# A change to a kernel

A Trainium2 kernel in raw Bass. Each change is traced through the code before it is run; then its result is given, and at the end why.

## The inputs

From the reference program:

~~~python
D_MODEL = 1024
BATCH = 1
SEQ = 512
DEPTH = 1
DEC_BATCH = 1
DEC_SEQ = 512
PAST_LEN = 128
D_POOL = 512
POOL_WINDOWS = (2, 4, 8, 16)
N_POOL_GROUPS = len(POOL_WINDOWS)
POOL_GROUP = D_POOL // N_POOL_GROUPS
D_HYENA = 512
HYENA_ORDER = 2
SHORT_CONV = 3
FILTER_EMB = 33
FILTER_HIDDEN = 64
DECAY_TARGET = 1e-2
FAST_DECAY_PCT = 0.3
SLOW_DECAY_PCT = 1.5
N_BRANCH = 2
D_IN = D_POOL + (HYENA_ORDER + 1) * D_HYENA + N_BRANCH * D_MODEL
PEER_HEADS = 8
PEER_NKEYS = 128
PEER_EXPERTS = PEER_NKEYS * PEER_NKEYS
PEER_DQ = 256
PEER_DHALF = PEER_DQ // 2
PEER_TOPK = 16
TOKEN_BLOCK = 128
EPS = 1e-6
kernel_name = "pool_hyena_peer_gated_encoder"
_drawn_inputs = setup_inputs
def setup_inputs(seed: int = 0) -> dict:
    key = jax.random.key(seed)
    ks = jax.random.split(key, 26)
    f32 = jnp.float32
    nrm = lambda k, shape, scale: jax.random.normal(k, shape, f32) * scale
    L_ = DEPTH
    return {
        "x_prompt": nrm(ks[0], (BATCH, SEQ, D_MODEL), 1.0),
        "x_sample": nrm(ks[1], (DEC_BATCH, DEC_SEQ, D_MODEL), 1.0),
        "norm1_g": 1.0 + nrm(ks[2], (L_, D_MODEL), 0.05),
        "w_in": nrm(ks[3], (L_, D_MODEL, D_IN), D_MODEL ** -0.5),
        "pool_w": nrm(ks[4], (L_, N_POOL_GROUPS, POOL_GROUP, POOL_GROUP), POOL_GROUP ** -0.5),
        "pool_scale": 1.0 + nrm(ks[5], (L_, D_POOL), 0.1),
        "conv_w": nrm(ks[6], (L_, SHORT_CONV, (HYENA_ORDER + 1) * D_HYENA), SHORT_CONV ** -0.5),
        "conv_b": nrm(ks[7], (L_, (HYENA_ORDER + 1) * D_HYENA), 0.01),
        "filt_w1": nrm(ks[8], (L_, FILTER_EMB, FILTER_HIDDEN), FILTER_EMB ** -0.5),
        "filt_b1": nrm(ks[9], (L_, FILTER_HIDDEN), 0.1),
        "filt_f1": 1.0 + nrm(ks[10], (L_, FILTER_HIDDEN), 0.1),
        "filt_w2": nrm(ks[11], (L_, FILTER_HIDDEN, FILTER_HIDDEN), FILTER_HIDDEN ** -0.5),
        "filt_b2": nrm(ks[12], (L_, FILTER_HIDDEN), 0.1),
        "filt_f2": 1.0 + nrm(ks[13], (L_, FILTER_HIDDEN), 0.1),
        "filt_w3": nrm(ks[14], (L_, FILTER_HIDDEN, 2 * D_HYENA), 0.04 * FILTER_HIDDEN ** -0.5),
        "hyena_bias": nrm(ks[15], (L_, D_HYENA), 1.0),
        "w_pool_out": nrm(ks[16], (L_, D_POOL, D_MODEL), D_POOL ** -0.5),
        "w_hyena_out": nrm(ks[17], (L_, D_HYENA, D_MODEL), D_HYENA ** -0.5),
        "w_o": nrm(ks[18], (L_, D_MODEL, D_MODEL), D_MODEL ** -0.5),
        "norm2_g": 1.0 + nrm(ks[19], (L_, D_MODEL), 0.05),
        "peer_wq": nrm(ks[20], (L_, D_MODEL, PEER_HEADS * PEER_DQ), D_MODEL ** -0.5),
        "peer_keys": nrm(ks[21], (L_, PEER_HEADS, 2, PEER_NKEYS, PEER_DHALF), PEER_DHALF ** -0.5),
        "peer_u": nrm(ks[22], (L_, PEER_EXPERTS, D_MODEL), D_MODEL ** -0.5),
        "peer_v": nrm(ks[23], (L_, PEER_EXPERTS, D_MODEL), PEER_TOPK ** -0.5),
        "normf_g": 1.0 + nrm(ks[24], (D_MODEL,), 0.05),
    }
def setup_inputs(seed=0):
    import zlib
    import numpy as np
    out = dict(_drawn_inputs(seed))
    spreads = {}
    factors = {'conv_b': 4.427, 'filt_b1': 3.514, 'filt_f1': 5.539, 'filt_b2': 3.551, 'filt_f2': 6.09}
    for name, (base, spread) in spreads.items():
        noise = np.random.default_rng([zlib.crc32(name.encode()), seed]).standard_normal(out[name].shape)
        drawn = base * np.exp(spread * noise) if base else spread * noise
        out[name] = __import__('jax').numpy.asarray(drawn.astype(out[name].dtype))
    for name, factor in factors.items():
        out[name] = (out[name] * factor).astype(out[name].dtype)
    return out
~~~

## The kernel

This version passes the check below. Parts that the changes do not touch are left out, as marked.

~~~python
from contextlib import ExitStack
import concourse.bass as bass
import numpy as np
from concourse import mybir
F32 = mybir.dt.float32
F32R = mybir.dt.float32r
U32 = mybir.dt.uint32
ALU = mybir.AluOpType
ACT = mybir.ActivationFunctionType
X = mybir.AxisListType.X
P = 128
D = 1024
KD = D // P
NSEQ = 2
L = 512
T = NSEQ * L
TT = T // P
LT = L // P
# ... lines 19 to 22 left out
N_FFT = 2 * L
# ... lines 24 to 34 left out
    def __init__(self, eng, sem, base=0, start=0):
        self.eng, self.sem, self.base, self.start, self.n = eng, sem, base, start, 0
# ... lines 37 to 51 left out
    def sem(self, name):
        self.held.append(self.nc.semaphore(name))
        self.sems.append(self.held[-1].__enter__())
        return self.sems[-1]
# ... lines 56 to 63 left out
def products(pe, out, w_hi, w_lo, m_hi, m_lo, first, last):
    pe.matmul(out, w_lo, m_hi, start=first, stop=False)
# ... lines 66 to 68 left out
DENSE = (2, 3, 4)
# ... lines 70 to 89 left out
def route_head(W, K, dve, s, scores, h):
# ... lines 91 to 93 left out
    yield
# ... lines 95 to 98 left out
    yield
# ... lines 100 to 102 left out
    yield
# ... lines 104 to 108 left out
    yield
# ... lines 110 to 112 left out
    yield
# ... lines 114 to 116 left out
    yield
    s.settle()
    s.did(dve.max(best[:, 8:16], W.pairs_rest))
    yield
    s.settle()
    s.did(dve.max_index(best_at[:, 8:16], best[:, 8:16], W.pairs_rest))
    yield
    s.settle()
def ranks(R, K, dve, s, lead):
# ... lines 126 to 129 left out
    yield
    s.settle()
    s.did(dve.tensor_copy(R.rank[:], R.rank_u[:]))
    yield
    s.settle()
def chosen_keys(R, dve, s, work, key, half, ready=None):
    hs, n = slice(4 * half, 4 * half + 4), 4 * TOPK
# ... lines 137 to 141 left out
    yield
# ... lines 143 to 146 left out
    yield
    s.settle()
    if ready:
        dve.wait_ge(*ready)
    for p in range(2):
        s.did(dve.tensor_reduce(key[:, p, half * n:half * n + n], pick[p].rearrange("p h r a -> p (h r) a"), X, ALU.add))
    yield
    s.settle()
def in_turn(*parts):
    parts = list(parts)
    while parts:
        for part in list(parts):
            try:
                next(part)
            except StopIteration:
                parts.remove(part)
        yield
# ... lines 164 to 169 left out
        return ap.rearrange("p (a b) -> p a b", a=shape[0])
    if len(shape) == 3:
        return ap.rearrange("p (a b c) -> p a b c", a=shape[0], b=shape[1])
    return ap
KB = 256
DFT_ORDER = (0, 4, 1, 5, 2, 6, 3, 7)
class Walk:
    def __init__(self, gen):
        self.gen, self.done, self.at = gen, 0, next(gen)
    def step(self):
        self.at, self.done = next(self.gen, None), self.done + 1
    def upto(self, now):
        while self.at is not None and self.at <= now:
            self.step()
class Small:
    def __init__(self, m, tag):
        self.ident = m.sb(f"{tag}_ident", [P, P])
# ... lines 187 to 198 stand in the diff
        self.xn, self.w_raw = cut(self.hand, 0, KD, L), [cut(self.hand, (16 + 4 * r) * KB, D) for r in range(3)]
        self.x_in, self.landed = [m.sem(f"next_x{t}") for t in range(LT)], [m.sem(f"next_w{r}") for r in range(3)]
class Pre:
    PASSES = 2
    COST = {"t1": 0.6, "z": 5.6, "a": 5.6, "x": 5.6, "mix": 1.0, "zt": 0.6, "f": 3.5, "i": 27.5, "n": 0.6, "ga": 5.6, "gb": 5.6,
            "o": 5.6, "r": 2.8, "t2": 0.6, "q": 5.6, "s": 1.4}
    def __init__(self, m, dram, tag, seq, split, units, banks, ring, small, given=None):
        self.dram, self.tag, self.seq, self.split, self.units = dram, tag, seq, split, units
        self.banks, self.ring, self.small = banks, ring, small
        self.ready = ("t1", 0) not in units
        self.late_x = units.index(("i", 0)) < units.index(("x", 0))
        self.kf = self.kf0 = None
        sem = lambda n: m.sem(f"{tag}_{n}")
        self.given, self.gain_in = given, sem("gain_in")
        self.x_in = given.x_in if given else [sem(f"x_in{t}") for t in range(LT)]
        self.squared, self.ms, self.root, self.inv = ([sem(f"{n}{w}") if w == 1 or not self.ready else None for w in range(3)] for n in (
            "squared", "ms", "root", "inv"))
        self.normed_done, self.turned, self.turn_hi, self.turn_done = ([sem(f"{n}{w}") if w == 1 or not self.ready else None for w in range(3)] for n in (
            "normed_done", "turned", "turn_hi", "turn_done"))
        self.xt_out = sem("xt_out")
        if not self.ready:
# ... lines 220 to 240 left out
        for kind, n in units:
# ... lines 242 to 247 left out
            used = {"o": 2, "i": 4}.get(kind, 4 if kind == "r" and n % KD == 0 else 0 if kind == "r" else 1)
# ... lines 249 to 253 left out
        for kind, n in units:
            used = {"o": 2, "i": 4}.get(kind, 4 if kind == "r" and n % KD == 0 else 0 if kind == "r" else 1)
# ... lines 256 to 261 left out
        self.bank_of, self.before, self.guest, taken = [], [], {}, []
# ... lines 263 to 275 left out
    def read_by(self, job):
        kind, n, u = self.owner[job]
        if kind in ("t1", "t2"):
# ... lines 279 to 285 left out
        if kind == "a":
            return self.a_in, n + 1
        if kind == "mix":
            return self.mix_done, n + 1
        if kind == "zt":
            return self.zt_done, n + 1
        if kind == "f":
            return self.f_read, n // 2 + 1
        if kind == "i":
            return self.y_added, u + 1
        if kind == "ga":
            return self.sig_done, 2 * n + 1
        if kind == "gb":
            return self.sig_done, 2 * n + 2
        if kind == "o":
            return self.gm, 2 * n + u + 1
        if kind == "r":
            return self.added, n // KD * 4 + u + 1
# ... lines 304 to 309 stand in the diff
        return self.banks[self.bank_of[self.job[kind, n] + u]]
    def free(self, pe, kind, n, u=0):
        before = self.before[self.job[kind, n] + u]
        if before is not None:
            pe.wait_ge(*before)
    def sync(self, sp):
        d, R = self.dram, self.ring
# ... lines 317 to 322 stand in the diff
        ci = 0
        for kind, n in self.units:
            yield (self.begin if kind in ("i", "t2") or (kind, n) == ("r", 0) else self.end)[kind, n]
            if (kind, n) in self.at_w:
                wi = self.at_w[kind, n]
                if wi + R < len(self.weights):
                    sp.wait_ge(self.w_used, wi + 1)
                    self.load_weight(sp, wi + R)
            if (kind, n) == ("t1", 2 * LT - 1):
                sp.wait_ge(self.normed_done[0], LT)
                for tt in range(LT):
                    sp.dma_start(self.x[:, tt], d["x"][self.seq + 1][:, tt]).then_inc(self.next_in[tt], 16)
            if (kind, n) == ("z", 2 * CT - 1) and not self.ready:
                sp.wait_ge(self.turned[2], 2 * LT)
            if (kind, n) == ("a", 0) and not self.ready:
                sp.wait_ge(self.turn_done[2], 2 * LT)
                sp.dma_start(d["xn1"].rearrange("p t d -> p (t d)"), self.x.rearrange("p t d -> p (t d)")).then_inc(self.next_out, 16)
            if (kind, n) == ("z", 2 * CT - 1) or kind in ("f", "i"):
                while ci < {"z": 4, "f": n + 5, "i": len(self.consts)}[kind]:
                    self.load_const(sp, ci)
                    ci += 1
                if self.kf is not None and kind != "i" and (kind == "z" or n % 2 == 0 and n < 6):
                    self.load_spectrum(sp, 0 if kind == "z" else n // 2 + 1)
            if kind == "a":
                if n:
                    sp.wait_ge(self.pooled_done, n)
                else:
                    sp.wait_ge(self.z_done, CT)
# ... lines 351 to 357 stand in the diff
            if kind == "t2" and n % 2 == 0:
                tt = n // 2
                sp.wait_ge(self.normed_done[1], tt + 1)
                at = (self.seq * LT + tt) * D
                if tt in self.stored:
                    sp.dma_start(d["xn2"][:, at:at + D], self.normed[tt % 2]).then_inc(self.n_out[tt % 2], 16)
                if tt == LT - 1:
                    sp.dma_start(self.keys, d["keys"]).then_inc(self.keys_in, 16)
                if tt == LT - 1:
                    if self.ready:
                        sp.wait_ge(self.turn_done[1], 2 * LT)
                        sp.dma_start(d["xt"][:, ND - 1].rearrange("p (k q) -> p k q", k=KD), self.xn_hi[:, :, 0:P]
                                     ).then_inc(self.xt_out, 16)
                    else:
                        sp.wait_ge(self.xt_done, 2 * (ND - 1))
                        sp.dma_start(d["xt"][:, 0:ND - 1].rearrange("p n d -> p (n d)"),
                                     self.x_t.rearrange("p n k q -> p (n k q)")).then_inc(self.xt_out, 16)
                    sp.dma_start(d["h"][:, self.seq * LT * D:(self.seq + 1) * LT * D],
# ... lines 376 to 380 left out
    def drain(self, sp):
        sp.wait_ge(self.h_out, 16)
        sp.wait_ge(self.xt_out, 16)
        if not self.ready:
# ... lines 385 to 388 left out
    def load_weight(self, sp, wi):
        kind, n = self.weights[wi]
        d = self.dram
        src = {"z": lambda: d["w_in"][(X1_T, V_T)[n % 2] + n // 2], "a": lambda: d["w_in"][A_T + n],
               "x": lambda: d["w_in"][X0_T + n], "ga": lambda: d["w_in"][GA_T + n], "gb": lambda: d["w_in"][GB_T + n],
               "o": lambda: d["w_out"][n], "r": lambda: d["w_o"][n % KD], "q": lambda: d["wq"][n]}[kind]()
        sp.dma_start(self.w_raw[wi % self.ring], src).then_inc(self.landed[wi % self.ring], 16)
    def first_loads(self, sp):
        d = self.dram
        for tt in range(LT):
            sp.dma_start(self.next.xn[:, :, tt * P:(tt + 1) * P],
                         d["xn1"][:, tt].rearrange("p (k q) -> p k q", k=KD)).then_inc(self.next.x_in[tt], 16)
        for r, tile in enumerate((X1_T, V_T, X1_T + 1)):
            sp.dma_start(self.next.w_raw[r], d["w_in"][tile]).then_inc(self.next.landed[r], 16)
    def load_const(self, sp, ci):
        if ci >= 4:
            sp.wait_ge(self.c_used, ci - 3)
        kind, n = self.consts[ci]
        if kind == "f":
            col = 4 * (n % 2) + n // 2
            src, dst = self.dram["dft"][:, :, col * P:(col + 1) * P], self.c_ring[ci % 4].rearrange("p (c q) -> p c q", c=LT)
        else:
            src, dst = self.dram["idft"][:, n], self.c_ring[ci % 4]
        sp.dma_start(dst, src).then_inc(self.c_in[ci % 4], 16)
    def load_spectrum(self, sp, kt):
        if kt >= 2:
            sp.wait_ge(self.f_read, kt - 1)
        for part in range(2):
            sp.dma_start(self.kf[kt % 2][:, part], self.dram["kf"][4 * part + kt]).then_inc(self.k_in[kt % 2], 16)
        if kt == 0:
            sp.dma_start(self.kf0, self.dram["kf"][8]).then_inc(self.k_in[0], 16)
    def load_residual(self, sp):
        sp.wait_ge(self.mx, KD)
        for tt in range(LT):
# ... lines 423 to 431 stand in the diff
                self.free(pe, kind, n)
                for k in range(4):
                    last = pe.transpose(self.bank(kind, n)[:, k * P:(k + 1) * P],
                                        self.normed[tt % 2][:, (4 * half + k) * P:(4 * half + k + 1) * P], S.ident[:])
                last.then_inc(self.turned[w], 1)
            elif kind in ("z", "a", "x", "ga", "gb", "q"):
                wi, w = self.at_w[kind, n], int(kind == "q")
                if w or not self.ready:
                    pe.wait_ge(self.turn_done[w], 2 * LT)
                else:
                    for tt in range(LT):
                        pe.wait_ge(self.x_in[tt], 16)
                self.weight_ready(pe, wi)
                self.free(pe, kind, n)
                for k in range(KD):
                    last = self.multiply(pe, self.bank(kind, n)[:], wi, k, (self.xn_hi, self.xn_lo), k, k == 0, k == KD - 1)
                last.then_inc(self.w_used, 1)
            elif kind == "zt":
                pe.wait_ge(self.z_done, CT)
                self.free(pe, kind, n)
                for c in range(CT):
                    last = pe.transpose(self.bank(kind, n)[:, c * P:(c + 1) * P], self.z[:, c, n * P:(n + 1) * P], S.ident[:])
                last.then_inc(self.zt_turned, 1)
            elif kind == "f":
# ... lines 456 to 463 left out
            elif kind == "i":
# ... lines 465 to 474 left out
            elif kind == "mix":
                pe.wait_ge(self.pooled_done, n + 1)
                self.free(pe, kind, n)
                pe.matmul(self.bank(kind, n)[:], S.pool_w[:, n], self.pooled, start=True, stop=True).then_inc(self.mixed, 1)
            elif kind == "o":
# ... lines 480 to 490 left out
            elif kind == "r":
                wi, k, p = self.at_w[kind, n], n % KD, n // KD
                pe.wait_ge(self.mx, k + 1)
                self.weight_ready(pe, wi)
                for u in range(4):
                    if k == 0:
                        self.free(pe, kind, n, u)
                    tt, cols = 2 * p + u // 2, slice(u % 2 * 512, u % 2 * 512 + 512)
                    out = self.bank(kind, p * KD, u)[:]
                    rows = slice(tt * P, (tt + 1) * P)
                    r = wi % self.ring
                    last = pe.matmul(out, self.mix[:, k, rows], self.w_raw[r][:, cols], start=k == 0, stop=k == KD - 1)
                last.then_inc(self.w_used, 1)
            elif kind == "s":
# ... lines 505 to 507 left out
                for tt in range(LT):
                    rows = slice(tt * P, (tt + 1) * P)
# ... lines 510 to 517 left out
    def multiply(self, pe, out, wi, at, moving, k, first, last):
        r, c = wi % self.ring, slice(at * P, (at + 1) * P)
        if wi in self.lows_of:
            return products(pe, out, self.w_hi_sb[r][:, c], self.w_lo_sb[r][:, c], moving[0][:, k], moving[1][:, k], first, last)
        return pe.matmul(out, self.w_raw[r][:, c], moving[0][:, k], start=first, stop=last)
    def scalar(self, act):
        S = self.small
        def split_weight(wi):
            r = wi % self.ring
            act.wait_ge(self.landed[r], 16 * (wi // self.ring + 1))
            if wi >= self.ring:
                act.wait_ge(self.w_used, wi - self.ring + 1)
            act.activation(self.w_hi_sb[r], self.w_raw[r], ACT.Copy).then_inc(self.w_hi, 1)
        def squares(w, tt):
            if w != 1:
                act.wait_ge((self.x_in, None, self.next_in)[w][tt], 16)
                src = self.x[:, tt]
            else:
                act.wait_ge(self.added, 2 * tt + 2)
                src = self.h[:, tt]
# ... lines 538 to 548 stand in the diff
                squares(0, tt)
            roots(0)
        for kind, n in self.units:
            if kind == "t1" and n == 0 and self.split:
# ... lines 553 to 561 stand in the diff
                act.wait_ge(self.turned[2], n + 1)
                act.activation(self.x[:, tt].rearrange("p (k t) -> p k t", k=KD)[:, 4 * half:4 * half + 4],
                               self.bank(kind, n)[:].rearrange("p (k t) -> p k t", k=4), ACT.Copy).then_inc(self.turn_done[2], 1)
            elif kind in ("t1", "t2"):
                w, tt, half = int(kind == "t2"), n // 2, n % 2
                act.wait_ge(self.turned[w], n + 1)
                dst = self.xn_hi[:, 4 * half:4 * half + 4, tt * P:(tt + 1) * P]
                src = self.bank(kind, n)[:].rearrange("p (k t) -> p k t", k=4)
                tile = self.seq * LT + tt
                if w and tile in DENSE and not self.ready:
                    d = DENSE.index(tile)
                    act.activation(self.x_t[:, d, 4 * half:4 * half + 4], src, ACT.Copy).then_inc(self.xt_done, 1)
                act.activation(dst, src, ACT.Copy).then_inc((self.turn_hi if self.split else self.turn_done)[w], 1)
            elif kind in ("z", "x"):
                c, col = self.conv_no(kind, n), (n // 2 + (X1_T, V_T)[n % 2] if kind == "z" else n + X0_T) - X0_T
                act.wait_ge(self.w_used, self.at_w[kind, n] + 1)
                if kind == "z" and n >= 2:
                    act.wait_ge(self.z_done, n // 2)
                if kind == "x" and not self.ready:
# ... lines 581 to 583 left out
                act.activation((self.uc[n % 2] if kind == "z" else self.uc0[n % len(self.uc0)]), self.bank(kind, n)[:],
                               ACT.Identity, bias=S.conv_b[:, col:col + 1], scale=S.conv_w[:, 1, col:col + 1]).then_inc(self.mid, 1)
            elif kind == "a":
                act.wait_ge(self.w_used, self.at_w[kind, n] + 1)
                if n:
                    act.wait_ge(self.pooled_done, n)
                else:
                    act.wait_ge(self.zeroed, 1)
                act.activation(self.a_pad[:, PAD:PAD + L], self.bank(kind, n)[:], ACT.Copy).then_inc(self.a_in, 1)
            elif kind == "mix":
                act.wait_ge(self.mixed, n + 1)
                act.activation(self.brp[:, n], self.bank(kind, n)[:], ACT.Copy,
                               scale=S.pool_scale[:, n:n + 1]).then_inc(self.mix_done, 1)
            elif kind == "zt":
                act.wait_ge(self.zt_turned, n + 1)
                act.activation(self.zt[:, n], self.bank(kind, n)[:], ACT.Copy).then_inc(self.zt_done, 1)
            elif kind in ("ga", "gb"):
                b = int(kind == "gb")
                act.wait_ge(self.w_used, self.at_w[kind, n] + 1)
# ... lines 603 to 613 stand in the diff
                    act.wait_ge(self.scored, n - 1)
                act.activation(self.q[n % 2], self.bank(kind, n)[:], ACT.Copy).then_inc(self.q_done, 1)
            elif kind == "s":
                self.collect(act, n)
            if (kind, n) in self.at_w and self.at_w[kind, n] + self.ring in self.lows_of:
                split_weight(self.at_w[kind, n] + self.ring)
    def collect(self, act, n):
        i = n // 2
        act.wait_ge(self.scored, n + 1)
        if n == 0:
            act.wait_ge(self.h_out, 16)
        if i >= 2:
            act.wait_ge(self.s_out[i % 2], 16 * (i // 2))
            act.wait_ge(self.routed_here, i - 1)
        src, dst = self.bank("s", n)[:].rearrange("p (t k) -> p t k", t=LT), self.sc[i % 2][:, :, n % 2]
        act.activation(dst, src, ACT.Copy).then_inc(self.s_read, 1)
# ... lines 630 to 642 stand in the diff
                dve.wait_ge(self.turned[0], 2 * LT)
            if tt >= 2:
                dve.wait_ge(self.turned[w], 2 * (tt - 1))
                if w == 1 and tt - 2 in self.stored:
                    dve.wait_ge(self.n_out[tt % 2], 16)
# ... lines 648 to 654 stand in the diff
            normalise(0, 0)
            normalise(0, 1)
        for kind, n in self.units:
            yield self.end[kind, n] + 0.8
            if kind == "n" and n % 2 and n // 2 + 2 < LT:
                normalise(2, n // 2 + 2)
            if kind in ("t1", "t2"):
                w, tt, half = int(kind == "t2"), n // 2, n % 2
                if self.split:
                    dve.wait_ge(self.turn_hi[w], n + 1)
                    at = slice(4 * half, 4 * half + 4), slice(tt * P, (tt + 1) * P)
                    dve.tensor_tensor(self.xn_lo[:, at[0], at[1]], self.bank(kind, n)[:].rearrange("p (k t) -> p k t", k=4),
                                      f32(self.xn_hi[:, at[0], at[1]]), ALU.subtract).then_inc(self.turn_done[w], 1)
                if half and tt + 2 < LT:
                    normalise(w, tt + 2)
# ... lines 670 to 675 stand in the diff
                                               in1=uc[:, 1:L], op0=ALU.mult, op1=ALU.add))
                s.settle()
                dve.scalar_tensor_tensor(out=uc[:, 0:L - 1], in0=ps[:, 1:L], scalar=w[:, 2, col:col + 1],
                                         in1=uc[:, 0:L - 1], op0=ALU.mult, op1=ALU.add).then_inc(self.conv, 1)
# ... lines 680 to 686 stand in the diff
                if kind == "x" and self.late_x:
                    self.hyena_out(dve, n)
            elif kind == "a":
                self.pool(dve, s, n)
            elif kind == "f" and n % 2:
                kt = n // 2
                re, im = self.bank(kind, n - 1), self.bank(kind, n)
                if self.kf is not None:
                    dve.wait_ge(self.k_in[kt % 2], 16 * (2 * (kt // 2 + 1) + (kt % 2 == 0)))
                    k_re, k_im, k_0 = self.kf[kt % 2][:, 0], self.kf[kt % 2][:, 1], self.kf0
                else:
                    dve.wait_ge(self.kf_done, 1)
                    k_re, k_im, k_0 = self.k_sb[:, kt], self.k_sb[:, 4 + kt], self.k_sb[:, 8]
                dve.wait_ge(self.c_used, self.consts.index((kind, n)) + 1)
                if kt:
                    dve.wait_ge(self.y_done, 2 * kt)
                dve.tensor_tensor(self.prods[0], re[:], k_re, ALU.mult)
# ... lines 704 to 709 left out
            elif kind == "i":
                dve.wait_ge(self.c_used, len(self.consts))
                for c in range(CT):
                    dve.scalar_tensor_tensor(out=self.z[:, c], in0=self.z[:, c], scalar=S.bias[:, c:c + 1],
                                             in1=self.bank(kind, n, c)[:], op0=ALU.mult, op1=ALU.add).then_inc(self.y_added, 1)
                    if not self.late_x:
                        self.hyena_out(dve, c)
            elif kind == "o":
                for b in range(2):
                    dve.wait_ge(self.sig_done, 2 * n + b + 1)
                    if b == 0:
                        dve.wait_ge(self.w_used, self.at_w[kind, n] + 1)
                    dve.tensor_tensor(self.sig[n % len(self.sig)][b], self.sig[n % len(self.sig)][b], self.bank(kind, n, b)[:],
                                      ALU.mult).then_inc(self.gm, 1)
                dve.wait_ge(self.gm, 2 * n + 2)
                dve.tensor_tensor(self.mix[:, n], self.sig[n % len(self.sig)][0], self.sig[n % len(self.sig)][1], ALU.add).then_inc(self.mx, 1)
            elif kind == "r" and n % KD == KD - 1:
                p = n // KD
                dve.wait_ge(self.w_used, self.at_w[kind, n] + 1)
                for u in range(4):
                    tt, cols = 2 * p + u // 2, slice(u % 2 * 512, u % 2 * 512 + 512)
                    if u % 2 == 0:
# ... lines 732 to 739 stand in the diff
        dve.wait_ge(self.conv, self.conv_no("x", j) + 1)
        dve.wait_ge(self.y_added, j + 1)
        dve.tensor_tensor(self.z[:, j], self.z[:, j], self.uc0[j % len(self.uc0)], ALU.mult).then_inc(self.yb, 1)
    def pool(self, dve, s, j):
        w, W = WINDOWS[j], L + 2 * PAD
        dve.wait_ge(self.a_in, j + 1)
        src, width, n = self.a_pad, 1, 0
        while width < w:
            span = W - 2 * width + 1
            s.did(dve.tensor_tensor(self.sums[n][:, 0:span], src[:, 0:span], src[:, width:width + span], ALU.add))
            s.settle()
            src, width, n = self.sums[n], 2 * width, 1 - n
        dve.wait_ge(self.cnt_in, 16 * (j + 1))
        if j:
            dve.wait_ge(self.mixed, j)
        s.did(dve.tensor_tensor(self.pooled, src[:, PAD - w // 2:PAD - w // 2 + L], self.inv_cnt, ALU.mult))
        s.settle()
# ... lines 757 to 764 left out
class Filters:
    def __init__(self, m, dram, arena, at, spread, cols, banks):
        self.dram, self.cols, self.banks = dram, cols, banks
# ... lines 768 to 779 left out
        sem = lambda n: m.sem(f"flt_{n}")
# ... lines 781 to 786 left out
    def load_first(self, sp):
        for dst, name in ((self.pos, "filt_pos"), (self.w1, "filt_w1"), (self.w2, "filt_w2"), (self.w3, "filt_w3"),
                          (self.vec, "filt_vec")):
            sp.dma_start(dst, self.dram[name]).then_inc(self.small_in, 16)
# ... lines 791 to 854 left out
        dve.tensor_tensor(self.even, self.fwd, self.bwd, ALU.add).then_inc(self.even_done, 1)
        dve.wait_ge(self.even_done, 1)
        dve.tensor_tensor(self.fwd, self.fwd, self.bwd, ALU.subtract).then_inc(self.even_done, 1)
    def keep_spec(self, dve, s, n):
        dve.wait_ge(self.spec_done, n + 1)
        src = self.banks[n % 2]
        if n < 8:
            dve.tensor_copy(self.k_sb[:, n], src[:]).then_inc(self.spec_read, 1)
        else:
            dve.wait_ge(self.spec_read, 8)
            s.did(dve.tensor_copy(self.k_sb[:, 8], self.k_sb[:, 0]))
            s.settle()
            s.did(dve.tensor_copy(self.k_sb[0:1, 8], src[0:1, :]))
            s.did(dve.memset(self.k_sb[0:1, 4], 0.0))
            s.settle()
            dve.sem_inc(self.kf_done, 1)
def units_of(ready):
    late_x = ready
# ... lines 873 to 880 stand in the diff
    rest += [("t2", n) for n in range(2 * LT)] + [("q", 0), ("q", 1)]
    for n in range(2, 2 * H):
        rest += [("s", n - 2), ("q", n)]
    rest += [("s", 2 * H - 2), ("s", 2 * H - 1)]
    return first + (dft + pools if late_x else pools + dft) + rest
def first_sequence(nc, dram, R, small, handed):
    with ExitStack() as ctx:
        m = Mem(nc, ctx)
        ctx.callback(m.release)
        arena, exact = m.sb("arena0", [P, 90 * KB]), m.sb("exact0", [P, 64 * KB], F32R)
        ss, rstd = m.sb("ss0", [P, 3 * LT]), m.sb("rstd0", [P, 3 * LT])
        banks = [m.ps(f"pre_ps{b}", [P, 512]) for b in range(6)]
        at = lambda kb, *shape: cut(arena, int(kb * KB), *shape)
        hand = handed.hand
        flt = Filters(m, dram, arena, 66 * KB, hand, [cut(hand, (24 + 2 * b) * KB, LT, P) for b in range(2)],
                      [m.ps(f"flt_ps{b}", [P, 512]) for b in range(2)])
        units = units_of(False)
        p = Pre(m, dram, "p0", 0, ("z", "a", "x", "ga", "gb", "q"), units, banks, 4, small)
        p.next = handed
        p.gain, p.ss, p.rstd, p.x_t = at(62, D), ss, rstd, at(40, ND - 1, KD, P)
        p.xn_hi, p.xn_lo = cut(exact, 0, KD, L), cut(exact, 16 * KB, KD, L)
# ... lines 902 to 905 left out
        p.uc0, p.brp = [at(16 + 2 * j, L) for j in range(CT)], at(24, CT, L)
        p.z, p.uc = at(40, CT, L), [at(48 + 2 * b, L) for b in range(2)]
        p.a_pad, p.sums = at(52, L + 2 * PAD), [at(54.0625 + 2.0625 * b, L + 2 * PAD) for b in range(2)]
        p.sq, p.sq_next, p.pooled, p.inv_cnt = at(48, D), at(54.0625, D), at(58.1875, L), at(50, L)
        p.c_ring = [at(32 + 2 * b, L) for b in range(4)]
        p.prods = [at(52 + 2 * b, L) for b in range(4)]
        p.sig = [[at(52 + 4 * n + 2 * b, L) for b in range(2)] for n in range(2)]
        p.h = at(16, LT, D)
        p.k_sb, p.kf_done = flt.k_sb, flt.kf_done
        p.y, p.zt = cut(hand, 0, KD, L), cut(hand, 16 * KB, LT, L)
        p.mix = at(66, KD, L)
        p.keys, p.q, p.sc = at(48, 2 * H, NK), [at(56 + 2 * b, L) for b in range(2)], [at(60 + 4 * b, LT, 2, NK) for b in range(2)]
        rooms = [Room(at(kb, 6 * NK)) for kb in (70, 73)]
        iota_in, steps, steps_r = m.sem("iota_in"), m.sem("s0_steps"), [m.sem(f"s0_steps_r{n}") for n in range(2)]
        block = ctx.enter_context(nc.Block())
        TAPS = {("z", 1): (0, 1), ("z", 2): (2, 3), ("z", 3): (4, 5), ("z", 4): (6, 7)}
        SPEC = {("z", 6): (0, 1), ("z", 7): (2, 3), ("a", 0): (4, 5), ("a", 1): (6, 7), ("a", 2): (8,)}
# ... lines 923 to 930 stand in the diff
            sp.dma_start(R.iota[:], dram["iota"]).then_inc(iota_in, 16)
            for unit in units:
                next(pre, None)
                for n in AHEAD.get(unit, ()):
                    flt.load_col(sp, n)
                if unit == ("x", 3):
                    flt.store(sp)
                if unit == ("t2", 2 * LT - 1):
                    sp.wait_ge(p.y_added, CT)
                    sp.wait_ge(p.next_out, 16)
                    p.first_loads(sp)
            p.drain(sp)
            sp.wait_ge(flt.kf_out, 16)
        @block.gpsimd
        def _(pool):
            pool.memset(p.a_pad, 0.0).then_inc(p.zeroed, 1)
            p.lows(pool)
        @block.tensor
        def _(pe):
            flt.net(pe, 0)
            pre = p.tensor(pe)
            next(pre)
            for unit in units:
                next(pre, None)
# ... lines 955 to 961 left out
        def _(act):
            pre = p.scalar(act)
            next(pre)
            next(pre)
            flt.sin(act, 0)
            for unit in units:
                next(pre, None)
# ... lines 969 to 971 left out
        def _(dve):
# ... lines 973 to 980 left out
            pre = p.vector(dve)
            next(pre)
            next(pre)
            for unit in units:
                if unit == ("o", 0):
                    dve.wait_ge(flt.kf_out, 16)
                next(pre, None)
# ... lines 988 to 1006 left out
def second_and_experts(nc, dram, R, small, handed, out):
# ... lines 1008 to 1017 left out
    SOFT = tuple(range(TT))
# ... lines 1019 to 1051 left out
    with ExitStack() as ctx:
# ... lines 1053 to 1060 left out
        ident = small.ident
# ... lines 1062 to 1079 left out
        x_t = place(16, KD, TD)
# ... lines 1081 to 1093 left out
        p = Pre(m, dram, "p1", 1, (), units, [wide[0], wide[1], job_ps[0], job_ps[1], gate_ps], 3, small, handed)
# ... lines 1095 to 1106 left out
        p.mix = at(48, KD, L)
# ... lines 1108 to 1131 left out
        added, ms, root, inv, normed, stored, cleared, pre_gone = (m.sem(f"e_{n}") for n in (
            "added", "ms", "root", "inv", "normed", "stored", "cleared", "pre_gone"))
        order, unit, held = [], 0, ()
        for n in range(CHUNK_AT[EARLY]):
            while unit < len(units) and p.begin[units[unit]] <= tick_of(n, LAG, ROWS) * US:
# ... lines 1137 to 1139 left out
                if kind == "r" and i % KD in (0, KD - 1):
                    held = () if i % KD else tuple(jobs)
# ... lines 1142 to 1154 left out
        def _(sp):
# ... lines 1156 to 1171 left out
            def load_dense(kind, j):
# ... lines 1173 to 1176 left out
                elif kind == 1:
# ... lines 1178 to 1188 left out
            pre = Walk(p.sync(sp))
# ... lines 1190 to 1194 left out
            for n in range(END):
                pre.upto(tick_of(n, LAG, ROWS) * US)
# ... lines 1197 to 1200 left out
                if n == LAST + 3:
                    assert pre.at is None
# ... lines 1203 to 1215 left out
                if n == LAST + 12:
                    sp.wait_ge(p.routed_here, H)
                    for d in range(ND):
                        sp.dma_start(x_t[:, :, d * P:(d + 1) * P], dram["xt"][:, d].rearrange("p (k q) -> p k q", k=KD)
# ... lines 1220 to 1274 left out
        def _(pe):
# ... lines 1276 to 1279 left out
            def turn_rows(g):
# ... lines 1281 to 1284 left out
                pe.transpose(row_ps, row_f[:], ident[:]).then_inc(rows_turned, 1)
            def turn_selection(d, e):
# ... lines 1287 to 1290 left out
                for a in range(2):
                    pe.transpose(tr_ps[:, a * P:(a + 1) * P], key[:, a], ident[:])
                pe.transpose(tr_ps[:, 2 * P:3 * P], gate_d[:].rearrange("p h r -> p (h r)"), ident[:]).then_inc(sel_turned, 1)
            def gates(c, u):
# ... lines 1295 to 1301 left out
                elif c == EARLY:
# ... lines 1303 to 1310 left out
            def product(j):
# ... lines 1312 to 1317 left out
                for k in range(KD):
                    last = pe.matmul(wide[j % 2][:, 0:TD], uw[j % NW][:, k * P:(k + 1) * P], x_t[:, k],
                                     start=k == 0, stop=k == KD - 1)
# ... lines 1321 to 1336 left out
            def turn_act(g):
# ... lines 1338 to 1340 left out
                pe.transpose(act_ps, act_e[:], ident[:]).then_inc(act_turned, 1)
# ... lines 1342 to 1356 left out
            pre = Walk(p.tensor(pe))
            jd, jq = 0, 0
            for n in range(END):
                pre.upto(tick_of(n, LAG, ROWS) * US)
# ... lines 1361 to 1386 left out
        def _(act):
# ... lines 1388 to 1423 left out
            def evict(c, u):
                k = c // 4
                act.wait_ge(hot_used, 2 * c + u + 1)
                if c % 4 == 0 and u == 0:
# ... lines 1428 to 1430 left out
                    elif ON_STAGE[k]:
# ... lines 1432 to 1452 left out
            def rms_root(n):
                act.wait_ge(ms, n + 1)
                act.activation(ss[:, n:n + 1], ss[:, n:n + 1], ACT.Sqrt).then_inc(root, 1)
            pre = Walk(p.scalar(act))
            jg = 0
            for n in range(END):
# ... lines 1459 to 1462 left out
                pre.upto(tick_of(n, LAG, ROWS) * US)
# ... lines 1464 to 1489 left out
        def _(dve):
            s = Steps(dve, steps)
            r = [Steps(dve, sem) for sem in (steps_r0, steps_r1)]
            def chosen(e):
# ... lines 1494 to 1496 left out
                ready = (sel_turned, DENSE.index(SOFT[e - 1]) + 1) if e and SOFT[e - 1] in DENSE else None
                yield from ranks(R, R.ranked[e % 2], dve, r[0], lead)
                for half in range(2):
                    yield from chosen_keys(R, dve, r[0], prod, key, half, ready)
# ... lines 1501 to 1587 left out
            def mean_square(n, src):
# ... lines 1589 to 1591 left out
                dve.tensor_scalar(ss[:, n:n + 1], ss[:, n:n + 1], 1.0 / D, EPS, ALU.mult, ALU.add).then_inc(ms, 1)
            def normalise(n, o):
                dve.wait_ge(root, n + 1)
                dve.reciprocal(ss[:, n:n + 1], ss[:, n:n + 1]).then_inc(inv, 1)
                dve.wait_ge(inv, n + 1)
# ... lines 1597 to 1599 left out
            def route_here(i):
                dve.wait_ge(p.s_read, 2 * i + 2)
                yield from in_turn(*(route_head(rooms[b], R.ranked[SOFT.index(tile) % 2], dve, r[b],
                                                p.sc[i % 2][:, tile - LT], i) for b, tile in enumerate(HERE)))
                dve.sem_inc(p.routed_here, 1)
            def route_tile(q):
                e = SOFT.index(ROUTED[q][0])
                for hd in range(H):
                    k = q * H + hd
                    dve.wait_ge(sc_in[k % NSC], 16 * (k // NSC + 1))
                    yield from route_head(rooms[1], R.ranked[e % 2], dve, r[1], sc[k % NSC], hd)
                    dve.sem_inc(scored, 1)
                yield from chosen(e)
            for _ in chosen(0):
                pass
            routes = [(first, pace, route_tile(q)) for q, (tile, first, pace) in enumerate(ROUTED)]
            routes += [(first, pace, chosen(e)) for e, (first, pace) in CHOSEN.items()]
            here = []
            def route_on(n, half):
                for first, pace, steps_of in routes:
                    if n >= first:
                        for _ in range((pace + half) // 2):
                            next(steps_of, None)
                for _ in range(2):
                    while here and next(here[0], "end") == "end":
                        here.pop(0)
            pre = Walk(p.vector(dve))
            jw, js = 0, 0
            for n in range(END):
                while pre.at is not None and pre.at <= tick_of(n, LAG, ROWS) * US:
                    pre.step()
                    kind, u = units[pre.done - 2] if pre.done >= 2 else ("", 0)
                    if kind == "s" and u % 2:
                        here.append(route_here(u // 2))
                if n == LAST + 1:
                    for steps_of in here:
                        for _ in steps_of:
                            pass
                    here.clear()
# ... lines 1639 to 1677 left out
def program(nc, dram, out):
    with ExitStack() as r_ctx:
        m = Mem(nc, r_ctx, "right")
        r_ctx.callback(m.release)
        R, small, handed = Routing(m), Small(m, "s"), Handed(m)
        first_sequence(nc, dram, R, small, handed)
        second_and_experts(nc, dram, R, small, handed, out)
def constants():
# ... lines 1686 to 1697 left out
    inv = fwd.T * (2.0 / N_FFT)
    inv[0] /= 2
    inv[L] /= 2
    n = np.arange(L)
    cnt = np.stack([np.minimum(n + w // 2, L) - np.maximum(n - w // 2, 0) for w in WINDOWS])
    def tiles(a):
        return a.reshape(-1, P, a.shape[-1]).transpose(1, 0, 2)
    f = lambda a: np.ascontiguousarray(a, dtype=np.float32)
    return {"filt_pos": f(pos), "decay": f(tiles(decay)), "dft": f(tiles(fwd)), "idft": f(tiles(inv)),
            "inv_cnt": f(1.0 / cnt), "ident": f(np.eye(P)), "iota": f(np.tile(np.arange(P), (P, 1)))}
def layouts(a):
# ... lines 1709 to 1713 left out
    conv = a["conv_w"][0]
    out = {
# ... lines 1716 to 1718 left out
        "w_o": a["w_o"][0].reshape(KD, P, D), "wq": stationary(a["peer_wq"][0]).reshape(-1, P, D),
        "pool_w": a["pool_w"][0].transpose(1, 0, 2), "pool_scale": cols(a["pool_scale"][0]),
        "conv_w": conv.reshape(3, -1, P).transpose(2, 0, 1), "conv_b": cols(a["conv_b"][0]),
# ... lines 1722 to 1726 left out
        "peer_ut": a["peer_u"][0].reshape(P, NK, KD, P).transpose(0, 3, 2, 1).reshape(P, P, D),
# ... lines 1728 to 1731 left out
def assemble(nc, arrays):
    dram = {n: nc.dram_tensor(f"in_{n}", v.shape, F32, kind="ExternalInput").ap() for n, v in arrays.items()}
    dram["x"] = (dram["x0"], dram["x1"])
    for n, shape in SCRATCH.items():
        dram[n] = nc.dram_tensor(f"tmp_{n}", shape, F32, kind="Internal").ap()
# ... lines 1737 to 1747 left out
~~~

## The check

Each version is built for the chip and then run in the instruction-level simulator with its race detector on. The run must end, and the outputs must be finite and agree with the reference within bounds. A version can fail by a data race, a semaphore race, a deadlock, NaN or inf, wrong values, a read of memory that it has not written, or a refusal by the build. The simulator fills memory that was never written with NaN and refuses most reads of bytes that still belong to an earlier tile.

## Change 1, to the kernel above

~~~diff
--- before.py
+++ after.py
@@ -187,12 +187,14 @@
         self.conv_w, self.conv_b = m.sb(f"{tag}_conv_w", [P, 3, 12]), m.sb(f"{tag}_conv_b", [P, 12])
         self.bias, self.pool_scale = m.sb(f"{tag}_bias", [P, CT]), m.sb(f"{tag}_pool_scale", [P, CT])
         self.pool_w = m.sb(f"{tag}_pool_w", [P, CT, P])
-        self.here = m.sem(f"{tag}_small_in")
+        self.here, self.ident_in = m.sem(f"{tag}_small_in"), m.sem(f"{tag}_ident_in")
+    def load_ident(self, sp, dram):
+        sp.dma_start(self.ident[:], dram["ident"]).then_inc(self.ident_in, 16)
     def load(self, sp, dram):
-        for dst, name in ((self.ident, "ident"), (self.conv_w, "conv_w"), (self.conv_b, "conv_b"),
+        for dst, name in ((self.conv_w, "conv_w"), (self.conv_b, "conv_b"),
                           (self.bias, "hyena_bias"), (self.pool_scale, "pool_scale"), (self.pool_w, "pool_w")):
             sp.dma_start(dst[:], dram[name]).then_inc(self.here, 16)
-    ALL = 6 * 16
+    ALL = 5 * 16
 class Handed:
     def __init__(self, m):
         self.hand = m.sb("hand", [P, 28 * KB])
@@ -304,6 +306,10 @@
         if kind == "q":
             return self.q_done, n + 1
         return self.s_read, n + 1
+    def halves(self, p):
+        if self.ready:
+            return range(LT) if p else ()
+        return range(2 * p, 2 * p + 2)
     def conv_no(self, kind, n):
         return n if kind == "z" else 2 * CT + n
     def bank(self, kind, n, u=0):
@@ -317,6 +323,8 @@
         if not self.given:
             for tt in range(LT):
                 sp.dma_start(self.x[:, tt], d["x"][self.seq][:, tt]).then_inc(self.x_in[tt], 16)
+            self.small.load_ident(sp, d)
+            yield -1.0
             sp.dma_start(self.gain, d["norm1_g"].broadcast_to([P, D])).then_inc(self.gain_in, 16)
             for wi in range(R):
                 self.load_weight(sp, wi)
@@ -351,7 +359,7 @@
                 sp.dma_start(self.inv_cnt, d["inv_cnt"][n:n + 1].broadcast_to([P, L])).then_inc(self.cnt_in, 16)
             if (kind, n) == ("r", 0):
                 self.load_residual(sp)
-            if (kind, n) == ("r", KD):
+            if (kind, n) == ("r", KD if self.ready else 0):
                 if not self.ready:
                     sp.wait_ge(self.normed_done[2], LT)
                 sp.dma_start(self.gain, d["norm2_g"].broadcast_to([P, D])).then_inc(self.gain_in, 16)
@@ -423,9 +431,11 @@
             sp.dma_start(self.h[:, tt], self.dram["x"][self.seq][:, tt]).then_inc(self.r_in[tt], 16)
     def tensor(self, pe):
         S = self.small
-        pe.wait_ge(S.here, S.ALL)
+        pe.wait_ge(S.ident_in, 16)
         for kind, n in self.units:
             yield self.begin[kind, n]
+            if (kind, n) == ("mix", 0):
+                pe.wait_ge(S.here, S.ALL)
             if kind in ("t1", "t2", "n"):
                 w, tt, half = ("t1", "t2", "n").index(kind), n // 2, n % 2
                 pe.wait_ge(self.normed_done[w], tt + 1)
@@ -538,11 +548,10 @@
             if tt:
                 act.wait_ge(self.squared[w], tt)
             act.activation(self.sq_next if w == 2 else self.sq, src, ACT.Square, accum_out=self.ss[:, w * LT + tt:w * LT + tt + 1]).then_inc(self.squared[w], 1)
-        def roots(w):
-            act.wait_ge(self.ms[w], 1)
-            c = slice(w * LT, (w + 1) * LT)
+        def roots(w, tiles=range(LT), times=1):
+            act.wait_ge(self.ms[w], times)
+            c = slice(w * LT + tiles[0], w * LT + tiles[-1] + 1)
             act.activation(self.rstd[:, c], self.ss[:, c], ACT.Sqrt).then_inc(self.root[w], 1)
-        act.wait_ge(S.here, S.ALL)
         yield 0.0
         if not self.ready:
             for tt in range(LT):
@@ -553,9 +562,12 @@
                 for wi in range(self.ring):
                     split_weight(wi)
             yield self.end[kind, n]
+            if (kind, n) == ("z", 0):
+                act.wait_ge(S.here, S.ALL)
             if (kind, n) == ("z", 2) and not self.ready:
                 for tt in range(LT):
                     squares(2, tt)
+            if (kind, n) == ("z", 4) and not self.ready:
                 roots(2)
             if kind == "n":
                 tt, half = n // 2, n % 2
@@ -603,11 +615,11 @@
                 if n >= len(self.sig):
                     act.wait_ge(self.mx, n - len(self.sig) + 1)
                 act.activation(self.sig[n % len(self.sig)][b], self.bank(kind, n)[:], ACT.Sigmoid).then_inc(self.sig_done, 1)
-            elif kind == "r" and n % KD == KD - 1 and n // KD == 1:
+            elif kind == "r" and n % KD == KD - 1 and self.halves(n // KD):
                 act.wait_ge(self.w_used, self.at_w[kind, n] + 1)
-                for tt in range(LT):
+                for tt in self.halves(n // KD):
                     squares(1, tt)
-                roots(1)
+                roots(1, self.halves(n // KD), n // KD + 1 if not self.ready else 1)
             elif kind == "q":
                 act.wait_ge(self.w_used, self.at_w[kind, n] + 1)
                 if n >= 2:
@@ -630,13 +642,13 @@
     def vector(self, dve):
         S = self.small
         s = Steps(dve, self.vsteps)
-        def scales(w):
-            c = slice(w * LT, (w + 1) * LT)
-            dve.wait_ge(self.squared[w], LT)
+        def scales(w, tiles=range(LT), times=1):
+            c = slice(w * LT + tiles[0], w * LT + tiles[-1] + 1)
+            dve.wait_ge(self.squared[w], tiles[-1] + 1)
             dve.tensor_scalar(self.ss[:, c], self.ss[:, c], 1.0 / D, EPS, ALU.mult, ALU.add).then_inc(self.ms[w], 1)
-            dve.wait_ge(self.root[w], 1)
+            dve.wait_ge(self.root[w], times)
             dve.reciprocal(self.rstd[:, c], self.rstd[:, c]).then_inc(self.inv[w], 1)
-            dve.wait_ge(self.inv[w], 1)
+            dve.wait_ge(self.inv[w], times)
             dve.wait_ge(self.gain_in, 32 if w == 1 and not self.ready else 16)
         def normalise(w, tt):
             if w == 2 and tt < 2:
@@ -648,7 +660,6 @@
             src = (self.h if w == 1 else self.x)[:, tt]
             dve.scalar_tensor_tensor(out=self.normed[tt % 2], in0=src, scalar=self.rstd[:, w * LT + tt:w * LT + tt + 1],
                                      in1=self.gain, op0=ALU.mult, op1=ALU.mult).then_inc(self.normed_done[w], 1)
-        dve.wait_ge(S.here, S.ALL)
         yield 0.0
         if not self.ready:
             scales(0)
@@ -670,6 +681,8 @@
             elif kind in ("z", "x"):
                 c, col = self.conv_no(kind, n), (n // 2 + (X1_T, V_T)[n % 2] if kind == "z" else n + X0_T) - X0_T
                 ps, w = self.bank(kind, n), S.conv_w
+                if (kind, n) == ("z", 0):
+                    dve.wait_ge(S.here, S.ALL)
                 uc = self.uc[n % 2] if kind == "z" else self.uc0[n % len(self.uc0)]
                 dve.wait_ge(self.mid, c + 1)
                 s.did(dve.scalar_tensor_tensor(out=uc[:, 1:L], in0=ps[:, 0:L - 1], scalar=w[:, 0, col:col + 1],
@@ -680,7 +693,7 @@
                 if kind == "z" and n % 2:
                     dve.wait_ge(self.conv, c + 1)
                     dve.tensor_tensor(self.z[:, n // 2], self.uc[0], self.uc[1], ALU.mult).then_inc(self.z_done, 1)
-                if (kind, n) == ("z", 1) and not self.ready:
+                if (kind, n) == ("z", 3) and not self.ready:
                     scales(2)
                     normalise(2, 0)
                     normalise(2, 1)
@@ -732,8 +745,11 @@
                         dve.wait_ge(self.r_in[tt], 16)
                     dve.tensor_tensor(self.h[:, tt, cols], self.h[:, tt, cols], self.bank("r", p * KD, u)[:],
                                       ALU.add).then_inc(self.added, 1)
-                if p:
+                if self.ready and p:
                     scales(1)
+                if not self.ready:
+                    scales(1, self.halves(p), p + 1)
+                if p == self.ready:
                     normalise(1, 0)
                     normalise(1, 1)
     def hyena_out(self, dve, j):
@@ -873,8 +889,8 @@
     first = [] if ready else [("t1", n) for n in range(2 * LT)]
     for n in range(2 * CT):
         first.append(("z", n))
-        if not ready and 2 <= n < 2 + LT:
-            first += [("n", 2 * n - 4), ("n", 2 * n - 3)]
+        if not ready and 4 <= n < 4 + LT:
+            first += [("n", 2 * n - 8), ("n", 2 * n - 7)]
     pools = [(k, n) for n in range(CT) for k in ("a", "x", "mix")]
     dft = [("zt", n) for n in range(LT)] + [("f", n) for n in range(8)] + [("i", 0)]
     rest = [(k, n) for n in range(KD) for k in ("ga", "gb", "o")] + [("r", n) for n in range(2 * KD)]
@@ -923,8 +939,9 @@
         AHEAD = {("z", 6): (2, 3), ("z", 7): (4, 5), ("a", 0): (6, 7), ("a", 1): (8,)}
         @block.sync
         def _(sp):
+            pre = p.sync(sp)
+            next(pre)
             flt.load_first(sp)
-            pre = p.sync(sp)
             next(pre)
             small.load(sp, dram)
             flt.load_rest(sp)
~~~

### Trace

**Step 1. The hunks.**
- `Small`: `ident` gets semaphore `ident_in` and its own `load_ident`. `ALL` drops to 80.
- `halves(p)`: new helper returning token tiles.
- `sync`, first loads: ident is loaded after x, then `yield -1.0`, then gain and weights.
- `sync`: the norm2 gain load moves from `("r", KD)` to `("r", 0)` in sequence 0.
- `tensor`: `here` is now awaited at `("mix", 0)`, and `ident_in` at the start.
- `scalar`: `roots` takes tiles and times. `here` is awaited at z0. `roots(2)` moves to z4. Squares for r go by halves.
- `vector`: `scales` takes tiles and times. `here` is awaited at z0. `scales(2)` and two `normalise(2, ..)` calls move from z1 to z3. `scales(1)` goes by halves, and `normalise(1, 0/1)` follows p=0.
- `units_of`: the n units follow z4..z7 instead of z2..z5.
- `first_sequence`: `next(pre)` now comes before `flt.load_first`, with a second `next` after it.

**Step 2. Count of `here`.** `load` lists conv_w, conv_b, hyena_bias, pool_scale and pool_w. That is five DMAs of 16, so 80 = `5 * 16`. `ident_in` gets one DMA, and `pe.wait_ge(S.ident_in, 16)` takes the full count.

**Step 3. Does any reader of the small tensors run before its wait?** PE reads `S.ident` in t1, n, zt and t2, all after `ident_in`. PE reads `S.pool_w` only in mix, and mix 0 waits for 80. ACT first reads `S.conv_b` and `S.conv_w` in z0, where the new wait stands after the yield and before the `kind in ("z", "x")` branch. `pool_scale` comes later on ACT. DVE reads `conv_w` in z0 after its wait, and `S.bias` in i0 later still. ACT and DVE code for t1 uses only x, ss, rstd, gain and normed. Sequence 1 also has z0 and mix 0 in its units. No reader is left uncovered.

**Step 4. Generator stepping on SP.** The old lines 317 to 322 hold six lines and no yield. Now the first `next` issues x and ident and stops at -1.0. The second issues gain and weights and stops at the first unit's yield. The loop's first `next` then runs that unit's body, as before. The new yield is inside `if not self.given:`, so sequence 1's `Walk(p.sync(sp))` has no extra stop. Neither `scalar` nor `vector` gained a yield, so `units[pre.done - 2]` keeps its meaning.

**Step 5. Order of the n units.** For n = 4, `("n", 0)` and `("n", 1)`; for n = 5, 2 and 3; for n = 7, 6 and 7. All eight appear once: z4 n0 n1 z5 n2 n3 z6 n4 n5 z7 n6 n7. They all precede a0.

**Step 6. Can `scales(2)` after z3 deadlock against `roots(2)` at z4?** ACT at z2 runs `squares(2, 0..3)`, waiting on `next_in`. SP issues those loads at t1 7 after `normed_done[0]` reaches 4. ACT at z3 waits `z_done` >= 1, given by DVE at z1, and then increments `mid`. DVE finishes z3, `scales(2)` sees squared 4 and increments `ms`, then waits for root 1. ACT at z4 reaches `roots(2)` before it waits on any z4 product, sees ms 1 and increments root. DVE then makes `normed_done[2]` 1 and 2. PE n0 needs 1, and n2 (tt=1) needs 2. DVE after n1 calls `normalise(2, 2)` with turned[2] >= 2, and after n3 `normalise(2, 3)` with turned[2] >= 4. Each producer is earlier on PE. The filter work that PE and DVE interleave at these units is left out. On the printed lines no cycle forms.

**Step 7. SP at z7 waits `turned[2]` >= 8, but n6 and n7 now come after z7 on PE. Is that a cycle?** SP's z7 body first waits on z7's `w_used` and loads its weight, then waits for 8. PE needs for n6 and n7 only `normed_done[2]` 3 and 4 and free banks. The spectra at z7 are (2, 3), whose columns SP loads under `AHEAD` at z6, already behind it. Columns (4, 5), loaded after the blocked body, serve a0. Thus PE reaches n7 without SP and the wait ends. The constants still follow that wait, so the `c_ring` loads still follow the transposes' reads of `normed`.

**Step 8. x and the scratch buffers.** ACT overwrites `x[:, tt]` at n after turned[2] >= n + 1, which follows normalise's read of x. SP stores xn1 after turn_done[2] >= 8, at a0, after n7. `sq_next`, 54.0625 to 58.0625 KiB, is still written at z2, and `scales(2)` has DVE wait for squared[2] 4 before the first pool writes `sums` there. No overlap is left open.

**Step 9. Banks.** `bank_of` and `before` are computed from `units`; the lines are left out. `free` waits on the earlier occupant's reader. The new order adds no reader that depends on a later PE unit, by steps 6 and 7.

**Step 10. The early gain load.** At `("r", 0)` SP waits `mx` 8 and then `normed_done[2]` 4. `normed_done[0]` 4 was awaited at t1 7. All norm1 reads of gain are complete before the overwrite at 62 to 66 KiB. mix starts at 66, sig ends at 60, and `sc` is written only at s. DVE waits `gain_in` 32 for w == 1, and the waits for 16 are over by then.

**Step 11. Halves by hand, sequence 0.** At r7, p=0: DVE adds u = 0..3, so added = 4. ACT `squares(1, 0)` waits 2 and `squares(1, 1)` waits 4 and squared 1. DVE `scales(1, range(0, 2), 1)` waits squared 2, writes ss columns 4:6 and makes ms 1. ACT takes the square root of 4:6 and makes root 1. DVE takes the reciprocal, waits inv 1 and gain 32. At r15: ACT waits added 6 and 8, and squared 2 and 3. DVE waits squared 4, writes 6:8 and makes ms 2. ACT's `n // KD + 1` is 2, root becomes 2, inv 2. Columns are disjoint and each semaphore has one incrementing engine. The two sides agree on `times`.

**Step 12. Sequence 1.** `halves(0)` is `()`, so r7 is skipped. `halves(1)` is `range(4)` with times 1, and DVE calls `scales(1)` only when p is 1. `p == self.ready` is 1 == True there, and 0 == False in sequence 0. Nothing is awaited twice.

**Step 13. `normalise(1, 0/1)` during r8..r15.** It reads `h[:, 0]` and `h[:, 1]`, whose four adds ACT awaited before squared 2, which DVE awaited. It writes both `normed` buffers. Their address is in left-out lines, though the wait in step 7 ties them to `c_ring`, 32 to 40 KiB. DVE waited for all `c_used` at i0, and PE completes in order, so the old transposes and constant reads are over. h ends at 32, z and x_t start at 40, mix runs 66 to 82: no printed buffer in use during r lies there. `sq` at 48 to 52 is written at r7, and keys arrive only after `normed_done[1]` 4. `normalise(1, 2)` comes after t2 1 with its turned wait, and its rstd column is covered by inv 2.

**Step 14. Weighing.** No hunk yields a fault on the printed lines. The riskiest new access is the early write of `normed` at r7 with the new gain. It is closed by `dve.wait_ge(self.c_used, len(self.consts))` at i0 and by `gain_in` 32. What remains is hidden placement and the interleaved filter code. The forecast is a pass.

Verdict before the run: it passes the check (chance of passing: 84 in 100).

### Result

The version passed the check. It also gave the right result on a Trainium2 chip.

## Why change 1 passed

A near version deadlocked:

~~~text
DeadlockException: Deadlock detected!
simulate(): machine quiescent with 19 timeline(s) still parked — deadlock:
  core 0 I-2521: parked on SemWait { wait: SyncWait { sync_type: semaphore, id: 134, ant_name: Some("p0_ms2"), wait_mode: sem_ge_imm, wait_value: Some(1), wait_reg: None }, receive_overhead_ns: 8 }
  core 0 I-2984: parked on SemWait { wait: SyncWait { sync_type: semaphore, id: 173, ant_name: Some("p0_mid"), wait_mode: sem_ge_imm, wait_value: Some(3), wait_reg: None }, receive_overhead_ns: 7 }
[cut]
~~~

From that version to this one:

~~~diff
--- before.py
+++ after.py
@@ -568,4 +568,5 @@
                 for tt in range(LT):
                     squares(2, tt)
+            if (kind, n) == ("z", 4) and not self.ready:
                 roots(2)
             if kind == "n":
~~~

The place most likely to break is the move of `scales(2)` on the Vector engine from z1 to z3. The Scalar engine waits in `roots(2)` through `act.wait_ge(self.ms[w], times)`, and only `scales(2)` raises `ms[2]`. To reach it, the Vector engine must pass `dve.wait_ge(self.mid, c + 1)` with 3 at z2 and 4 at z3. Those increments come from the Scalar activations of z2 and z3.

Here `if (kind, n) == ("z", 4) and not self.ready:` puts `roots(2)` after both activations. Thus `mid` reaches 4, `scales(2)` raises `ms[2]`, and z4 goes on.

The near version lacks that line, so `roots(2)` follows the squares at z2, ahead of the z2 activation. `mid` stays at 2. The message shows I-2521 parked on `p0_ms2` for 1 and I-2984 parked on `p0_mid` for 3. They are likely Scalar at z2 and Vector at z2, since the message names no engine. The other parked timelines likely follow from these.

The kernel before the change also had `roots(2)` at z2, but there `scales(2)` ran at z1, which needs `mid` of only 2. The rule comes from the code: an engine's wait must not stand ahead of its own increment that the producer needs.

The trace in hindsight. Step 6 decided it: it puts the z3 `mid` increment ahead of `roots(2)` at z4 and `scales(2)` between them. The near run confirms that this order matters.

Step 3 is false in "uses only x, ss, rstd, gain and normed": the t1 code also touches the banks, `xn_hi`, `xn_lo` and, through `split_weight`, `w_raw` and `w_hi_sb`. None is a small tensor, so its finding stands.

Step 7 is false in "PE needs for n6 and n7 only `normed_done[2]` 3 and 4": both units have tt = 3, so `pe.wait_ge(self.normed_done[w], tt + 1)` asks for 4 in each, and 3 is what n4 and n5 need. The fourth increment comes from `normalise(2, 3)` after n3, which needs no later SP step, so its conclusion stands.

Step 6 left the interleaved filter code open, step 9 the bank tables and step 13 the address of `normed`. Step 12 takes the units of sequence 1 from a left-out call. The simulator pass settles these for the simulated run, and the chip run gave the right result.

To carry over. When a statistic's Vector step moves to a later unit of interleaved engine streams, check that the Scalar wait on it stands after every Scalar increment the Vector engine needs to reach that step.
